# Moving the FFN input transposes out of the gate/up phase into the pair-forming step of the cross-attention phase, now a generator woven between matmuls, with a new DRAM layout for the forms

A Trainium2 kernel in Tile, reviewed for correctness before it was run.

## The reference

~~~python
import jax, jax.numpy as jnp
from jax import lax
import numpy as np
D_MODEL = 1024
BATCH = 1
SEQ = 2048
DEPTH = 1
DEC_BATCH = 8
DEC_SEQ = 16
PAST_LEN = 256
CHUNK = 64
N_PREV_CHUNKS = 8
ATT_PAST = N_PREV_CHUNKS * CHUNK
BAND = ATT_PAST + CHUNK
D_MIX = D_MODEL
D_ATT = D_MIX // 2
ATT_HEADS = 8
ATT_HEAD_DIM = D_ATT // ATT_HEADS
D_CONV = D_MIX - D_ATT
CONV_WIDTH = 31
REL_CLIP = 128
N_MEM = 256
MEM_HEADS = 4
MEM_HEAD_DIM = D_MODEL // MEM_HEADS
D_FF = -(-8 * D_MODEL // (3 * 256)) * 256
D_IN = 3 * D_ATT + 2 * D_CONV
EPS = 1e-6
NEG_INF = -1e30
kernel_name = "hybrid_streaming_encoder_step"
def rmsnorm(x, g):
    xf = x.astype(jnp.float32)
    y = xf * lax.rsqrt(jnp.mean(xf * xf, axis=-1, keepdims=True) + EPS)
    return (y * g.astype(jnp.float32)).astype(x.dtype)
def layernorm(x, g, b):
    xf = x.astype(jnp.float32)
    mu = jnp.mean(xf, axis=-1, keepdims=True)
    xc = xf - mu
    var = jnp.mean(xc * xc, axis=-1, keepdims=True)
    y = xc * lax.rsqrt(var + EPS) * g.astype(jnp.float32) + b.astype(jnp.float32)
    return y.astype(x.dtype)
def band_attention(q, k_ext, v_ext, key_valid, rel_bias):
    n_chunks = q.shape[1] // CHUNK
    qi = jnp.arange(CHUNK)[:, None]
    kj = jnp.arange(BAND)[None, :]
    dist = jnp.clip(qi + ATT_PAST - kj, -REL_CLIP, REL_CLIP) + REL_CLIP
    bias = rel_bias[:, dist].astype(jnp.float32)
    scale = ATT_HEAD_DIM ** -0.5
    def one_chunk(c):
        start = c * CHUNK
        qc = lax.dynamic_slice_in_dim(q, start, CHUNK, axis=1)
        kc = lax.dynamic_slice_in_dim(k_ext, start, BAND, axis=1)
        vc = lax.dynamic_slice_in_dim(v_ext, start, BAND, axis=1)
        valid = lax.dynamic_slice_in_dim(key_valid, start, BAND)
        s = jnp.einsum("bqhd,bkhd->bhqk", qc, kc, preferred_element_type=jnp.float32) * scale + bias
        s = jnp.where(valid[None, None, None, :], s, NEG_INF)
        p = jax.nn.softmax(s, axis=-1)
        return jnp.einsum("bhqk,bkhd->bqhd", p.astype(vc.dtype), vc)
    out = lax.map(one_chunk, jnp.arange(n_chunks))
    return jnp.moveaxis(out, 0, 1).reshape(q.shape)
def parallel_mixer(h, past_k, past_v, n_past_valid, keep, conv_buf,
                   w_in, rel_bias, conv_w, conv_b, cln_g, cln_b, w_out):
    B, T, _ = h.shape
    proj = h @ w_in
    q, k, v, u_val, u_gate = jnp.split(
        proj, [D_ATT, 2 * D_ATT, 3 * D_ATT, 3 * D_ATT + D_CONV], axis=-1)
    q = q.reshape(B, T, ATT_HEADS, ATT_HEAD_DIM)
    k = k.reshape(B, T, ATT_HEADS, ATT_HEAD_DIM)
    v = v.reshape(B, T, ATT_HEADS, ATT_HEAD_DIM)
    t_pad = (-T) % CHUNK
    pad = lambda a: jnp.pad(a, ((0, 0), (0, t_pad), (0, 0), (0, 0)))
    k_ext = jnp.concatenate([past_k, pad(k)], axis=1)
    v_ext = jnp.concatenate([past_v, pad(v)], axis=1)
    key_valid = jnp.concatenate([jnp.arange(ATT_PAST) >= ATT_PAST - n_past_valid,
                                 jnp.arange(T + t_pad) < T])
    att = band_attention(pad(q), k_ext, v_ext, key_valid, rel_bias)[:, :T]
    att = att.reshape(B, T, D_ATT)
    end = ATT_PAST + T
    new_k = k_ext[:, end - keep:end]
    new_v = v_ext[:, end - keep:end]
    u = u_val * jax.nn.sigmoid(u_gate)
    u_ext = jnp.concatenate([conv_buf, u], axis=1)
    c = lax.conv_general_dilated(
        u_ext, conv_w[:, None, :], window_strides=(1,), padding="VALID",
        dimension_numbers=("NWC", "WIO", "NWC"), feature_group_count=D_CONV) + conv_b
    c = jax.nn.silu(layernorm(c, cln_g, cln_b))
    new_conv = u_ext[:, -(CONV_WIDTH - 1):]
    y = jnp.concatenate([att, c], axis=-1) @ w_out
    return y, new_k, new_v, new_conv
def memory_kv(mem, g_mem, w_mk, w_mv):
    B = mem.shape[0]
    m = rmsnorm(mem, g_mem)
    mk = (m @ w_mk).reshape(B, N_MEM, MEM_HEADS, MEM_HEAD_DIM)
    mv = (m @ w_mv).reshape(B, N_MEM, MEM_HEADS, MEM_HEAD_DIM)
    return mk, mv
def memory_attention(h, mk, mv, w_mq, w_mo):
    B, T, _ = h.shape
    q = (h @ w_mq).reshape(B, T, MEM_HEADS, MEM_HEAD_DIM)
    s = jnp.einsum("bthd,bmhd->bhtm", q, mk, preferred_element_type=jnp.float32) * (MEM_HEAD_DIM ** -0.5)
    p = jax.nn.softmax(s, axis=-1)
    o = jnp.einsum("bhtm,bmhd->bthd", p.astype(mv.dtype), mv).reshape(B, T, D_MODEL)
    return o @ w_mo
def encoder_layer(x, past_k, past_v, n_past_valid, keep, conv_buf, mk, mv,
                  g_mix_pre, g_mix_post, w_in, rel_bias, conv_w, conv_b, cln_g, cln_b, w_out,
                  g_mem_pre, g_mem_post, w_mq, w_mo,
                  g_ffn_pre, g_ffn_post, w_gate, w_up, w_down):
    h = rmsnorm(x, g_mix_pre)
    y, new_k, new_v, new_conv = parallel_mixer(h, past_k, past_v, n_past_valid, keep, conv_buf,
                                               w_in, rel_bias, conv_w, conv_b, cln_g, cln_b, w_out)
    x = x + rmsnorm(y, g_mix_post)
    h = rmsnorm(x, g_mem_pre)
    x = x + rmsnorm(memory_attention(h, mk, mv, w_mq, w_mo), g_mem_post)
    h = rmsnorm(x, g_ffn_pre)
    f = (jax.nn.silu(h @ w_gate) * (h @ w_up)) @ w_down
    x = x + rmsnorm(f, g_ffn_post)
    return x, new_k, new_v, new_conv
def setup_inputs(seed: int = 0) -> dict:
    key = jax.random.key(seed)
    ks = iter(jax.random.split(key, 40))
    f32 = jnp.float32
    nrm = lambda shape, s: jax.random.normal(next(ks), shape, f32) * s
    gain = lambda shape: 1.0 + nrm(shape, 0.02)
    R = min(ATT_PAST, PAST_LEN)
    return {
        "x_prompt": nrm((BATCH, SEQ, D_MODEL), 1.0),
        "x_sample": nrm((DEC_BATCH, DEC_SEQ, D_MODEL), 1.0),
        "cache_att_k": nrm((DEPTH, DEC_BATCH, R, ATT_HEADS, ATT_HEAD_DIM), 1.0),
        "cache_att_v": nrm((DEPTH, DEC_BATCH, R, ATT_HEADS, ATT_HEAD_DIM), 1.0),
        "cache_conv": nrm((DEPTH, DEC_BATCH, CONV_WIDTH - 1, D_CONV), 0.5),
        "cache_mem_k": nrm((DEPTH, DEC_BATCH, N_MEM, MEM_HEADS, MEM_HEAD_DIM), 1.0),
        "cache_mem_v": nrm((DEPTH, DEC_BATCH, N_MEM, MEM_HEADS, MEM_HEAD_DIM), 1.0),
        "mem_prompt": nrm((BATCH, N_MEM, D_MODEL), 1.0),
        "g_mix_pre": gain((DEPTH, D_MODEL)),
        "g_mix_post": gain((DEPTH, D_MODEL)),
        "w_in": nrm((DEPTH, D_MODEL, D_IN), D_MODEL ** -0.5),
        "rel_bias": nrm((DEPTH, ATT_HEADS, 2 * REL_CLIP + 1), 0.1),
        "conv_w": nrm((DEPTH, CONV_WIDTH, D_CONV), CONV_WIDTH ** -0.5),
        "conv_b": nrm((DEPTH, D_CONV), 0.01),
        "cln_g": gain((DEPTH, D_CONV)),
        "cln_b": nrm((DEPTH, D_CONV), 0.01),
        "w_out": nrm((DEPTH, D_MIX, D_MODEL), D_MIX ** -0.5),
        "g_mem_pre": gain((DEPTH, D_MODEL)),
        "g_mem_post": gain((DEPTH, D_MODEL)),
        "g_mem_kv": gain((DEPTH, D_MODEL)),
        "w_mq": nrm((DEPTH, D_MODEL, D_MODEL), D_MODEL ** -0.5),
        "w_mk": nrm((DEPTH, D_MODEL, D_MODEL), D_MODEL ** -0.5),
        "w_mv": nrm((DEPTH, D_MODEL, D_MODEL), D_MODEL ** -0.5),
        "w_mo": nrm((DEPTH, D_MODEL, D_MODEL), D_MODEL ** -0.5),
        "g_ffn_pre": gain((DEPTH, D_MODEL)),
        "g_ffn_post": gain((DEPTH, D_MODEL)),
        "w_gate": nrm((DEPTH, D_MODEL, D_FF), D_MODEL ** -0.5),
        "w_up": nrm((DEPTH, D_MODEL, D_FF), D_MODEL ** -0.5),
        "w_down": nrm((DEPTH, D_FF, D_MODEL), D_FF ** -0.5),
    }
def reference(x_prompt, x_sample, cache_att_k, cache_att_v, cache_conv, cache_mem_k, cache_mem_v,
              mem_prompt, g_mix_pre, g_mix_post, w_in, rel_bias, conv_w, conv_b, cln_g, cln_b, w_out,
              g_mem_pre, g_mem_post, g_mem_kv, w_mq, w_mk, w_mv, w_mo,
              g_ffn_pre, g_ffn_post, w_gate, w_up, w_down):
    B, T_p, _ = x_prompt.shape
    Bs, T_s, _ = x_sample.shape
    R = cache_att_k.shape[2]
    keep_prompt = min(ATT_PAST, T_p)
    xp, xs = x_prompt, x_sample
    akp, avp, cvp, mkp, mvp, aks, avs, cvs = [], [], [], [], [], [], [], []
    for l in range(DEPTH):
        w = (g_mix_pre[l], g_mix_post[l], w_in[l], rel_bias[l], conv_w[l], conv_b[l], cln_g[l], cln_b[l],
             w_out[l], g_mem_pre[l], g_mem_post[l], w_mq[l], w_mo[l],
             g_ffn_pre[l], g_ffn_post[l], w_gate[l], w_up[l], w_down[l])
        zeros_kv = jnp.zeros((B, ATT_PAST, ATT_HEADS, ATT_HEAD_DIM), xp.dtype)
        zeros_conv = jnp.zeros((B, CONV_WIDTH - 1, D_CONV), xp.dtype)
        mk_p, mv_p = memory_kv(mem_prompt, g_mem_kv[l], w_mk[l], w_mv[l])
        xp, nk_p, nv_p, nc_p = encoder_layer(xp, zeros_kv, zeros_kv, 0, keep_prompt, zeros_conv,
                                             mk_p, mv_p, *w)
        past_pad = ((0, 0), (ATT_PAST - R, 0), (0, 0), (0, 0))
        pk = jnp.pad(cache_att_k[l], past_pad)
        pv = jnp.pad(cache_att_v[l], past_pad)
        xs, nk_s, nv_s, nc_s = encoder_layer(xs, pk, pv, R, R, cache_conv[l],
                                             cache_mem_k[l], cache_mem_v[l], *w)
        akp.append(nk_p); avp.append(nv_p); cvp.append(nc_p); mkp.append(mk_p); mvp.append(mv_p)
        aks.append(nk_s); avs.append(nv_s); cvs.append(nc_s)
    new_att_k_prompt = jnp.stack(akp, 0)
    new_att_v_prompt = jnp.stack(avp, 0)
    new_conv_prompt = jnp.stack(cvp, 0)
    new_mem_k_prompt = jnp.stack(mkp, 0)
    new_mem_v_prompt = jnp.stack(mvp, 0)
    new_att_k_sample = jnp.stack(aks, 0)
    new_att_v_sample = jnp.stack(avs, 0)
    new_conv_sample = jnp.stack(cvs, 0)
    return (xp, xs, new_att_k_prompt, new_att_v_prompt, new_conv_prompt, new_mem_k_prompt,
            new_mem_v_prompt, new_att_k_sample, new_att_v_sample, new_conv_sample)
_drawn_inputs = setup_inputs
def setup_inputs(seed=0):
    import zlib
    import numpy as np
    out = dict(_drawn_inputs(seed))
    spreads = {}
    factors = {'g_mix_pre': 2.788,
     'g_mix_post': 3.61,
     'rel_bias': 5.07,
     'conv_b': 3.786,
     'cln_g': 3.196,
     'cln_b': 6.872,
     'g_mem_pre': 4.542,
     'g_mem_post': 13.574,
     'g_mem_kv': 2.837,
     'g_ffn_pre': 11.198,
     'g_ffn_post': 22.425}
    for name, (base, spread) in spreads.items():
        noise = np.random.default_rng([zlib.crc32(name.encode()), seed]).standard_normal(out[name].shape)
        drawn = base * np.exp(spread * noise) if base else spread * noise
        out[name] = __import__('jax').numpy.asarray(drawn.astype(out[name].dtype))
    for name, factor in factors.items():
        out[name] = (out[name] * factor).astype(out[name].dtype)
    return out
~~~

## The kernel before

This version passed the check below.

Parts that the change does not touch are left out, as marked.

~~~python
from contextlib import ExitStack
from itertools import islice
import concourse.bass as bass
import concourse.tile as tile
from concourse import mybir
from concourse.masks import make_identity
F32 = mybir.dt.float32
F32R = mybir.dt.float32r
BF16 = mybir.dt.bfloat16
AF = mybir.ActivationFunctionType
ALU = mybir.AluOpType
AX = mybir.AxisListType
PSUM = bass.MemoryType.PSUM
DRAM = bass.MemoryType.DRAM
P = 128
D = 1024
KC = D // P
NPT = 16
S_TILE = 16
H = 8
DH = 64
MH = 4
NM = 256
CW = 31
HALO = CW - 1
NF = 22
DEC_B = 8
DEC_S = 16
PAST = 256
EPS = 1e-6
NEG = -1e30
RATE = 1.0
DEPTH = 2
WEIGH = (122, 124)
FROM = 2
F2 = 2
SLAST = NPT * (H - 1) + 4
MID = 4
TR0 = [12, 8]
MM = [12, 14, 4, 6]
HP = 100
HP2 = 200
GROUPS = [[[0, 1, 2], [3, 4, 5]], [[6, 7, 8], [9, 10, 11]], [[12, 13, 14], [15, S_TILE]]]
PAIRS = [[((t, 0), (t + 3, 0), P) for t in (0, 1, 2)], [((t, 0), (t + 3, 0), P) for t in (6, 7, 8)],
         [((12, 0), (14, 0), P), ((13, 0), (15, 0), P), ((S_TILE, 0), (S_TILE, 64), 64)]]
TFORM = (0, 5, 1, 2, 4, 6, 3)
BFORM = {0: ((1, 0, 0),), 1: ((1, 1, 1), (-1, 0, 1), (1, 0, 0)), 2: ((1, 1, 0),), 3: ((1, 1, 1), (-1, 0, 1)),
# ... lines 48 to 66 left out
class Region:
    def __init__(self):
        self.tags = {}
    def lay(self, arena, start, *entries):
# ... lines 71 to 75 left out
        return self
    def at(self, tag, kb, *places):
        self.tags[tag] = [[arena.find(int(o * 256)) for arena, offs in places for o in offs], int(kb * 256), 0]
        return self
# ... lines 80 to 106 left out
class Build:
    def __init__(self, tc, A, phases):
# ... lines 109 to 113 left out
        with ExitStack() as ctx:
# ... lines 115 to 118 left out
            if "cross" in phases:
                with ExitStack() as c:
                    self.gffn = self.flex(c, (1024, F32))
                    with ExitStack() as c2:
                        self.phase_cross(c2)
# ... lines 124 to 128 left out
    def early(self, ctx):
# ... lines 130 to 133 left out
        self.w = Region().lay(sbF, 0, ("wf", 4, 3)).lay(sbR, 72, ("wh", 4, 4), ("wl", 4, 4))
        self.psa = Region().lay(ps, 0, ("mm", 2, 4), ("tr", 4, 2))
        self.ap = (Region()
                   .lay(sbF, 12, ("gbc", 4, 1), ("xt", 4, 2), ("junk", 2, 1), ("ut", 3.1171875, 6))
                   .lay(sbF, 12, ("qhx", 1.5, 2), ("qlx", 1.5, 2), ("kxx", 0.5, 2), ("vo", 1, 3), ("ko", 2, 5))
                .lay(sbF, 44.75, ("us", 5.75, 1), ("cwt", 0.484375, 1), ("cvec", 0.0625, 1), ("half", 0.0625, 1))
                   .lay(fb, 0, ("ct", 3, 5), ("bst", 0.03125, 2), ("bmv", 0.03125, 2), ("ss", 0.03125, 6),
                        ("rstd", 0.03125, 6))
                   .lay(fa, 0, ("xn", 2, 2), ("z", 2, 2), ("th", 2, 1), ("sg", 1.5, 2),
# ... lines 143 to 154 left out
        self.kept = Region().lay(sbF, 0, ("attT", 32, 1), ("sums", 0.5, 1), ("attS", 2, 1))
        self.attT = self.t(self.kept, [P, 4, NPT * P], F32, "attT")
        self.sums = self.t(self.kept, [P, NPT, H], F32, "sums")
        self.attS = self.t(self.kept, [P, 4, P], F32, "attS")
        self.attention()
# ... lines 160 to 165 left out
    def flex(self, ctx, *parts):
        out = []
        for words, dt in parts:
            pool = ctx.enter_context(self.tc.tile_pool(name=self.nm("flex"), bufs=1, reuse_waits="tile"))
            out.append(Arena(pool.tile([P, words], dt, tag="flex", name=self.nm("flexb"))))
        return out if len(out) > 1 else out[0]
    def t(self, pool, shape, dt, tag, bufs=None):
        if isinstance(pool, Region):
            return pool.tile(shape, dt, tag)
        kw = {} if bufs is None else {"bufs": bufs}
        return pool.tile(shape, dt, tag=tag, name=self.nm(tag), **kw)
    def dram(self, name, shape, dt=F32):
        if name in self.A:
            return self.A[name]
        return self.t(self.dpool, shape, dt, name)
    def setup(self):
        nc, A = self.nc, self.A
        enter = lambda n, **kw: self.ctx.enter_context(self.tc.tile_pool(name=self.nm(n), bufs=1, **kw))
        self.const = enter("const")
        self.dpool = enter("dram", space=DRAM)
        sb, ps = enter("sb"), enter("ps", space=PSUM)
        self.sbF = Arena(sb.tile([P, 13120], F32, tag="f", name="sbf"))
        sbr = Arena(sb.tile([P, 22528], F32R, tag="r", name="sbr"))
        self.xctx = ExitStack()
        sx = self.xctx.enter_context(self.tc.tile_pool(name=self.nm("sx"), bufs=1))
        self.sbR = Joined(sbr, Arena(sx.tile([P, 5120], F32R, tag="x", name="sbx")))
        self.ps = Arena(ps.tile([P, 4096], F32, tag="p", name="psb"))
        self.ident = self.t(self.const, [P, P], F32, "ident")
        make_identity(nc, self.ident)
        self.mhalf = self.t(self.const, [P, 4], F32, "mhalf")
        nc.gpsimd.memset(self.mhalf[:, :], -0.5)
        self.f1s = self.dram("f1s", [P, KC, MH, NM])
        self.f2s = self.dram("f2s", [P, KC, D])
        self.qs = [self.dram(f"qs{i}", [2, P, NPT * P]) for i in range(4)]
        self.ks = [self.dram(f"ks{i}", [2, P, NPT * P]) for i in range(4)]
        self.vs = [self.dram(f"vs{i}", [P, 4, NPT, P]) for i in range(2)]
        self.cs = [self.dram(f"cs{i}", [P, 4 * P]) for i in range(NPT + 1)]
        self.x1 = [self.dram(f"x1_{i}", [P, D]) for i in range(NPT + 1)]
        self.x2 = [self.dram(f"x2_{i}", [P, D]) for i in range(NPT + 1)]
        self.hn = [self.dram(f"hn{g}", [P, 3, 7, 512]) for g in range(3)]
        self.af = [self.dram(f"af{g}", [P, NF // 2, 7, 3 * P]) for g in range(3)]
        self.vsamp = self.dram("vsampd", [P, 512])
    def bias_tables(self, pool):
        nc, A = self.nc, self.A
        fb = self.t(pool, [H, 768], F32, "fb")
        rv = self.t(pool, [H, 256], F32, "rv")
        nc.sync.dma_start(rv[:, :], A["rel_rev"])
        nc.vector.memset(fb[:, :511], 0.0)
        nc.vector.tensor_scalar(fb[:, :511], fb[:, :511], rv[:, 0:1], None, ALU.add)
        nc.vector.tensor_copy(fb[:, 511:767], rv[:, :])
        fd = self.t(self.dpool, [H, 768], F32, "fd")
        nc.sync.dma_start(fd[:, :767], fb[:, :767])
        yield
        toep = self.t(self.dpool, [H, P, 5 * P], F32, "toep")
        f0 = fd[0, :]
        nc.gpsimd.dma_start(toep[:, :, :], bass.AP(f0.tensor, f0.offset + 127, [[768, H], [-1, P], [1, 5 * P]]))
        self.toep = [toep[h] for h in range(H)]
    def rows(self, name, t):
        A = self.A
        if t == S_TILE:
            return A[name + "_sample"][:, :]
        return A[name + "_prompt"][t * P:(t + 1) * P, :]
    def wload(self, src, hi=None, lo=None):
        nc = self.nc
        wf = self.t(self.w, [P, D], F32, "wf")
        self.last_load = nc.sync.dma_start(wf[:, :], src)
        if hi is None:
            hi = self.t(self.w, [P, D], F32R, "wh")
            lo = self.t(self.w, [P, D], F32R, "wl")
        nc.scalar.copy(hi[:, :], wf[:, :])
        self.lo_engine.tensor_tensor(lo[:, :], wf[:, :], hi[:, :].bitcast(F32), ALU.subtract)
        return hi, lo
# ... lines 238 to 242 left out
    def mm3h(self, y, lh, ll, rh, rl, start, stop):
        nc = self.nc
        for x, (l, r) in enumerate(((lh, rh), (lh, rl), (ll, rh))):
            for o in range(2):
                nc.tensor.matmul(y[o], l, r[:, o * 512:(o + 1) * 512], start=start and x == 0,
                                 stop=stop and x == 2)
    def rstd(self, pool, ss, scale):
        nc = self.nc
        r = self.t(pool, [P, 1], F32, "rstd", 6)
        if scale is None:
            nc.gpsimd.tensor_scalar(r[:, :], ss, EPS, None, ALU.add)
        else:
            nc.gpsimd.tensor_scalar(r[:, :], ss, scale, EPS, ALU.mult, ALU.add)
        nc.gpsimd.tensor_tensor(r[:, :], r[:, :], self.mhalf[:, 0:1], ALU.pow)
        return r
    def rms(self, pool, src):
        nc = self.nc
        junk = self.t(pool, [P, D], BF16, "junk", 1)
        ss = self.t(pool, [P, 1], F32, "ss", 6)
        nc.scalar.activation(junk[:, :], src, AF.Square, accum_out=ss[:, :])
        return self.rstd(pool, ss[:, :], 1.0 / D)
    def prenorm(self, pool, pspool, xt, gbc, hi, lo, tag="tr", keep=False):
        nc = self.nc
        r = self.rms(pool, xt[:, :])
        h = self.t(pool, [P, D], F32, "hn", 1) if keep else xt
        nc.vector.scalar_tensor_tensor(h[:, :], xt[:, :], r[:, :], gbc[:, :], ALU.mult, ALU.mult)
        ps = self.t(pspool, [P, KC, P], F32, tag)
        for k in range(KC):
            nc.tensor.transpose(ps[:, k, :], h[:, k * P:(k + 1) * P], self.ident[:, :])
        nc.scalar.copy(hi, ps[:, :, :])
        nc.vector.tensor_tensor(lo, ps[:, :, :], hi.bitcast(F32), ALU.subtract)
    def prenorm_halves(self, pool, pspool, xt, gbc, hi, lo):
        nc = self.nc
        r = self.rms(pool, xt[:, :])
        nc.vector.scalar_tensor_tensor(xt[:, :], xt[:, :], r[:, :], gbc[:, :], ALU.mult, ALU.mult)
        for k0 in range(0, KC, 4):
            ps = self.t(pspool, [P, 4, P], F32, "tr")
            for k in range(4):
                nc.tensor.transpose(ps[:, k, :], xt[:, (k0 + k) * P:(k0 + k + 1) * P], self.ident[:, :])
            sl = slice(k0, k0 + 4)
            nc.scalar.copy(hi[:, sl, :], ps[:, :, :])
            nc.vector.tensor_tensor(lo[:, sl, :], ps[:, :, :], hi[:, sl, :].bitcast(F32), ALU.subtract)
    def postnorm(self, pool, y, xt, gbc, dst, dma=None, bufs=2):
        nc = self.nc
        r = self.rms(pool, y)
        o = self.t(pool, [P, D], F32, "po", bufs)
        nc.vector.scalar_tensor_tensor(o[:, :], y, r[:, :], gbc[:, :], ALU.mult, ALU.mult)
        nc.gpsimd.tensor_tensor(o[:, :], o[:, :], xt[:, :], ALU.add)
        nc.gpsimd.dma_start(dst, o[:, :])
    def finish(self, pool, y, xt, gbc, dst, parts, engine):
        nc = self.nc
        cols = [slice(x * D // parts, (x + 1) * D // parts) for x in range(parts)]
# ... lines 295 to 389 left out
    def phase_proj(self):
# ... lines 391 to 435 left out
        LOWP = 1000
# ... lines 437 to 491 left out
        def together(gens):
            while gens:
                for g in list(gens):
# ... lines 495 to 498 left out
                    yield
        def pairs(tiles, cts, first=0):
            norms = [conv_norm(t, cts, (first + x) * P) for x, t in enumerate(tiles)]
            return [together(norms[x:x + 2]) for x in range(0, len(norms), 2)]
# ... lines 503 to 506 left out
        for gi, subs in enumerate(GROUPS):
# ... lines 508 to 510 left out
            L = npr * P
# ... lines 512 to 665 left out
    def attention(self):
# ... lines 667 to 814 left out
        LT = 4
        LV = 6
# ... lines 817 to 959 left out
    def cross_sample(self, pool, ps_so, ps_p):
# ... lines 961 to 977 left out
        def load(src):
            wf = self.t(pool, [P, D], F32, "wf")
            nc.sync.dma_start(wf[:, :], src)
            return wf
        def transposed(src, dst, scale=1.0):
            th = self.t(pool, [P, KC, P], F32R, "sTh", 1)
            tl = self.t(pool, [P, KC, P], F32R, "sTl", 1)
# ... lines 985 to 1014 left out
        def clear():
            for s in (DEC_B - 2, DEC_B - 1):
                blank(s)
        def gather(dst, src, g):
            own, other = slice(g * 64, g * 64 + 64), slice(64 - g * 64, P - g * 64)
            nc.scalar.copy(dst[own], src[other])
# ... lines 1021 to 1052 left out
        for x, (s, half) in enumerate(jobs):
            kh, kl = next(ahead)
            cur = pd
            if half == 1 and s + 1 < DEC_B:
                pd = pad(s + 1, qT)
            if half == 0 and s % 4 == 0:
                sc = self.t(ps_so, [P, MH, NM], F32, "so")
            for k in range(4):
                kk = 4 * half + k
                for y, r in enumerate((kh, kl)):
                    nc.tensor.matmul(sc[:, kk // 2, :], cur[:, kk, :], r[:, k, :],
                                     start=s % 4 == 0 and kk % 4 == 0 and y == 0,
                                     stop=s % 4 == 3 and kk % 4 == 3 and y == 1, skip_group_check=True)
            if half == 1 and s % 4 == 3:
                gather(z, sc, s // 4)
            yield
        clear()
        nmx = self.t(pool, [P, MH], F32, "nmx", 1)
        nc.vector.tensor_reduce(nmx[:, :], z[:, :, :], axis=AX.X, op=ALU.max, negate=True)
        sm = self.t(pool, [P, MH], F32, "sm", 1)
        for h_ in range(MH):
            nc.scalar.activation(z[:, h_, :], z[:, h_, :], AF.Exp, bias=nmx[:, h_:h_ + 1], accum_out=sm[:, h_:h_ + 1])
        ri = self.t(pool, [P, MH], F32, "ri", 1)
        nc.vector.reciprocal(ri[:, :], sm[:, :])
        for h_ in range(MH):
            nc.vector.tensor_scalar(z[:, h_, :], z[:, h_, :], ri[:, h_:h_ + 1], None, ALU.mult)
        yield
        pT = []
# ... lines 1081 to 1087 left out
        for x, (s, b) in enumerate(jobs):
            vh, vl = next(ahead)
            cur = pd
            if b == 1 and s + 1 < DEC_B:
                pd = pad(s + 1, pT)
            if b == 0 and s % 4 == 0:
                o = self.t(ps_so, [P, MH, NM], F32, "so")
            for h_ in range(MH):
                hc = slice(h_ * NM, (h_ + 1) * NM)
                for y, r in enumerate((vh, vl)):
                    nc.tensor.matmul(o[:, h_, :], cur[:, 2 * h_ + b, :], r[:, hc],
                                     start=s % 4 == 0 and b == 0 and h_ % 2 == 0 and y == 0,
                                     stop=s % 4 == 3 and b == 1 and h_ % 2 == 1 and y == 1, skip_group_check=True)
            if b == 1 and s % 4 == 3:
                gather(of, flat(o), s // 4)
            yield
# ... lines 1104 to 1109 left out
        nc.sync.dma_start(xt[:, :], self.x1[S_TILE])
        self.postnorm(pool, flat(y), xt, gpost, self.x2[S_TILE], bufs=1)
    def phase_cross(self, ctx):
        nc, A = self.nc, self.A
        sbF, sbR = self.sbF, self.sbR
        fr = Joined(*self.flex(ctx, *[(1024, F32R)] * 11))
        pool = (Region().lay(sbF, 0, ("stg", 4, 3), ("gpre", 4, 1), ("junk", 2, 1), ("hn", 4, 1), ("xt", 4, 3))
                .lay(sbF, 34.5, ("gpost", 4, 1), ("z", 4, 2), ("po", 4, 1), ("ss", 0.015625, 6),
                     ("rstd", 0.015625, 6), ("nmx", 0.03125, 2), ("sm", 0.03125, 2), ("ri", 0.03125, 2))
                .at("sh", 4, (sbR, [44, 40, 24])).at("sl", 4, (sbR, [52, 48, 28]))
                .lay(sbF, 0, ("na", 4, 1), ("nb", 4, 1), ("nt", 4, 1)))
        for k, o in enumerate((56, 64, 80, 0, 8, 16, 72, 88)):
            pool.lay(sbR, o, (f"f1{k}h", 4, 1), (f"f1{k}l", 4, 1))
        spots = [(sbR, o) for o in (32, 36, 96, 100, 104)] + [(fr, 4 * i) for i in range(11)]
        for i, (arena, o) in enumerate(spots):
            pool.at(f"f2{i // 2}{'hl'[i % 2]}", 4, (arena, [o]))
        ps_t = ps_s = ps_y = (Region().at("y", 4, (self.ps, [4, 0])).lay(self.ps, 8, ("t", 4, 1), ("s", 4, 1)))
        self.lo_engine = nc.vector
        gpre = self.gain(pool, "g_mem_pre", "gpre")
        gpost = self.gain(pool, "g_mem_post", "gpost")
        def load(src, tag, engine=nc.vector):
            wf = self.t(pool, [P, D], F32, "stg")
            nc.sync.dma_start(wf[:, :], src)
            wh = self.t(pool, [P, D], F32R, tag + "h", 1)
            wl = self.t(pool, [P, D], F32R, tag + "l", 1)
            nc.scalar.copy(wh[:, :], wf[:, :])
            engine.tensor_tensor(wl[:, :], wf[:, :], wh[:, :].bitcast(F32), ALU.subtract)
            return wh, wl
        def norm(t):
            xt = self.t(pool, [P, D], F32, "xt", 4)
            nc.sync.dma_start(xt[:, :], self.x1[t])
            hh = self.t(pool, [P, KC, P], F32R, "sh", 3)
            hl = self.t(pool, [P, KC, P], F32R, "sl", 3)
            self.prenorm(pool, ps_t, xt, gpre, hh[:, :, :], hl[:, :, :], tag="t", keep=True)
            return xt, hh, hl
        def scores(hh, hl, where="s"):
            s = self.t(ps_s, [P, 2, 512], F32, where)
            for k in range(KC):
                self.mm3h(halves(s), hh[:, k, :], hl[:, k, :], f1[k][0], f1[k][1], k == 0, k == KC - 1)
            sv = s[:, :, :].rearrange("p a (h n) -> p (a h) n", n=NM)
            nmx = self.t(pool, [P, MH], F32, "nmx", 2)
            nc.vector.tensor_reduce(nmx[:, :], sv, axis=AX.X, op=ALU.max, negate=True)
            z = self.t(pool, [P, MH, NM], F32, "z", 2)
            sm = self.t(pool, [P, MH], F32, "sm", 2)
            for h in range(MH):
                self.last_exp = nc.scalar.activation(z[:, h, :], sv[:, h, :], AF.Exp, bias=nmx[:, h:h + 1],
                                                     accum_out=sm[:, h:h + 1])
            ri = self.t(pool, [P, MH], F32, "ri", 2)
            nc.vector.reciprocal(ri[:, :], sm[:, :])
            for h in range(MH):
                nc.vector.tensor_scalar(z[:, h, :], z[:, h, :], ri[:, h:h + 1], None, ALU.mult)
            return z
        def probs(z):
            pt = self.t(ps_t, [P, KC, P], F32, "t")
            for k in range(KC):
                nc.tensor.transpose(pt[:, k, :], z[:, k // 2, (k % 2) * P:(k % 2 + 1) * P], self.ident[:, :])
            ph = self.t(pool, [P, KC, P], F32R, "sh", 3)
            pl = self.t(pool, [P, KC, P], F32R, "sl", 3)
            nc.scalar.copy(ph[:, :, :], pt[:, :, :])
            self.last_split = nc.vector.tensor_tensor(pl[:, :, :], pt[:, :, :], ph[:, :, :].bitcast(F32), ALU.subtract)
            return ph, pl
        def values(t, xt, ph, pl):
            y = self.t(ps_y, [P, 2, 512], F32, "y")
            for k in range(KC):
                if t == NPT - 2 and k == MID:
                    self.last_probs = probs(z)
                self.mm3h(halves(y), ph[:, k, :], pl[:, k, :], f2[k][0], f2[k][1], k == 0, k == KC - 1)
            self.postnorm(pool, y[:, :, :].rearrange("p a b -> p (a b)"), xt, gpost, self.x2[t], bufs=1)
        gffn = self.gain(Region().at("gffn", 4, (self.gffn, [0])), "g_ffn_pre", "gffn")
        def natural(g, p):
            n = PAIRS[g][p][2]
            xa = self.t(pool, [P, 2, 512], F32, "na")[:n]
            xb = self.t(pool, [P, 2, 512], F32, "nb")[:n]
            tt = self.t(pool, [P, 2, 512], F32, "nt")[:n]
            dst = self.hn[g]
            for x, (t, r0) in zip((xa, xb), PAIRS[g][p][:2]):
                x2 = x.rearrange("p a b -> p (a b)")
                nc.sync.dma_start(x2, self.x2[t][r0:r0 + n, :])
                junk = self.t(pool, [P, D], BF16, "junk", 1)
                ss = self.t(pool, [P, 1], F32, "ss", 6)
                nc.scalar.activation(junk[:n, :], x2, AF.Square, accum_out=ss[:n, :])
                r = self.t(pool, [P, 1], F32, "rstd", 6)
                nc.gpsimd.tensor_scalar(r[:n, :], ss[:n, :], 1.0 / D, EPS, ALU.mult, ALU.add)
                nc.gpsimd.tensor_tensor(r[:n, :], r[:n, :], self.mhalf[:n, 0:1], ALU.pow)
                nc.vector.scalar_tensor_tensor(x2, x2, r[:n, :], gffn[:n, :], ALU.mult, ALU.mult)
            nc.gpsimd.tensor_tensor(tt[:, 0, :], xb[:, 0, :], xa[:, 0, :], ALU.subtract)
            nc.gpsimd.dma_start(dst[:n, p, 0:2, :], xa)
            nc.gpsimd.tensor_tensor(tt[:, 1, :], xb[:, 1, :], tt[:, 0, :], ALU.subtract)
            nc.gpsimd.dma_start(dst[:n, p, 4:6, :], tt)
            nc.gpsimd.tensor_tensor(xb[:, 0, :], xb[:, 1, :], xb[:, 0, :], ALU.subtract)
            nc.gpsimd.dma_start(dst[:n, p, 2:4, :], xb)
            nc.gpsimd.tensor_tensor(xa[:, 1, :], tt[:, 1, :], xa[:, 1, :], ALU.subtract)
            nc.gpsimd.dma_start(dst[:n, p, 6, :], xa[:, 1, :])
        self.natural = natural
        todo = [(g, p) for g in range(3) for p in range(3)]
        hq = {0: norm(0)}
        f1 = [load(self.f1s[:, k, :, :].rearrange("p h n -> p (h n)"), f"f1{k}",
                   nc.gpsimd if k in (1, 3, 5) else nc.vector) for k in range(KC)]
        hq[1] = norm(1)
        z = scores(*hq[0][1:], "y")
        f2 = []
        def more(n, event):
            with self.tc.issue_after(event.ins):
                for k in range(len(f2), min(len(f2) + n, KC)):
                    f2.append(load(self.f2s[:, k, :], f"f2{k}"))
        more(F2, self.last_exp)
        for t in range(NPT):
            pp = probs(z) if t < NPT - 1 else self.last_probs
            if t == 0:
                more(KC, self.last_split)
            if t + 1 < NPT:
                z = scores(*hq[t + 1][1:])
            if t + 2 < NPT:
                hq[t + 2] = norm(t + 2)
            values(t, hq.pop(t)[0], *pp)
            for g, p in list(todo):
                ready = all(x == S_TILE or x < t for x, _ in PAIRS[g][p][:2])
                if ready and t >= 4:
                    natural(g, p)
                    todo.remove((g, p))
                    break
        self.todo = todo
    def shift_caches(self, name, s):
        keep = PAST - DEC_S
        src = self.A["cache_att_" + name][s, DEC_S:, :]
        dst = self.A[f"new_att_{name}_sample"][s, :keep, :]
        order = [[512, keep], [PAST * 512, 2], [1, 512]]
        self.nc.sync.dma_start(bass.AP(dst.tensor, dst.offset, order), bass.AP(src.tensor, src.offset, order))
    def gate_up(self, ctx):
        nc, A = self.nc, self.A
        sbF, sbR = self.sbF, self.sbR
        t6h, t6l, w8, fx, af0, af1 = self.flex(ctx, (1536, F32R), (1536, F32R), (1024, F32R), (1536, F32), (2688, F32),
                                               (2688, F32))
        pool = (Region().at("wf", 4, (sbF, [12, 18, 46.5, 22]))
                .at("s", 2, (sbF, [26, 28, 38.5])).at("nat", 2, (sbF, [40.5, 42.5, 44.5]))
                .at("x1", 1.5, (sbF, [30, 31.5])).at("x2", 1.5, (sbF, [33, 34.5]))
                .at("x3", 1.5, (sbF, [36]), (fx, [0])).at("th", 1.5, (fx, [1.5, 3, 4.5]))
                .at("wh", 2, (sbR, [68, 72, 76, 80, 84, 88, 92, 104]), (w8, [0]))
                .at("wl", 2, (sbR, [70, 74, 78, 82, 86, 90, 94, 106]), (w8, [2]))
                .at("af", 10.5, (af0, [0]), (af1, [0])).at("t6h", 6, (t6h, [0])).at("t6l", 6, (t6l, [0])))
        for j, (oh, ol) in enumerate(((0, 6), (12, 18), (56, 62), (24, 30), (36, 42), (48, 96))):
            pool.at(f"t{j}h", 6, (sbR, [oh])).at(f"t{j}l", 6, (sbR, [ol]))
        ps_mm = ps_tr = Region().at("mm", 2, (self.ps, [8, 10, 0, 2, 4, 6])).at("tr", 2, (self.ps, [12, 14]))
        ts = [None] * 7
        def tform(g, j):
            hi = self.t(pool, [P, 4, 3 * P], F32R, f"t{j}h")
            lo = self.t(pool, [P, 4, 3 * P], F32R, f"t{j}l")
            for p in range(3):
                n = PAIRS[g][p][2]
                x = self.t(pool, [P, 512], F32, "nat")
                nc.sync.dma_start(x[:n, :], self.hn[g][:n, p, TFORM[j], :])
                ps = self.t(ps_tr, [P, 4, P], F32, "tr")
                for k in range(4):
                    nc.tensor.transpose(ps[:, k, :n], x[:n, k * P:(k + 1) * P], self.ident[:n, :n])
                c = slice(p * P, p * P + n)
                nc.scalar.copy(hi[:, :, c], ps[:, :, :n])
                nc.vector.tensor_tensor(lo[:, :, c], ps[:, :, :n], hi[:, :, c].bitcast(F32), ALU.subtract)
            return hi, lo
        def wforms(f):
            g = self.t(pool, [P, 2, 512], F32, "wf")
            u = self.t(pool, [P, 2, 512], F32, "wf")
            nc.sync.dma_start(g[:, :, :], A["w_gate"][f].rearrange("p (a b) -> p a b", a=2))
            self.last_load = nc.sync.dma_start(u[:, :, :], A["w_up"][f].rearrange("p (a b) -> p a b", a=2))
            hs = [self.t(pool, [P, 512], F32R, "wh") for _ in range(7)]
            ls = [self.t(pool, [P, 512], F32R, "wl") for _ in range(7)]
            tt = nc.gpsimd.tensor_tensor
            src = {0: g[:, 0, :], 2: g[:, 1, :], 5: u[:, 1, :], 3: u[:, 0, :]}
            for j in (4, 1, 6):
                src[j] = self.t(pool, [P, 512], F32, "s")[:, :]
            tt(src[4], u[:, 0, :], u[:, 1, :], ALU.add)
            tt(src[1], src[4], g[:, 0, :], ALU.subtract)
            tt(src[3], g[:, 0, :], u[:, 0, :], ALU.subtract)
            tt(src[6], g[:, 1, :], src[1], ALU.subtract)
            for j in range(7):
                nc.scalar.copy(hs[j][:, :], src[j])
                nc.vector.tensor_tensor(ls[j][:, :], src[j], hs[j][:, :].bitcast(F32), ALU.subtract)
            return [(h, l) for h, l in zip(hs, ls)]
        def product(ps, j, n, w, start):
            (wh, wl), (th, tl) = w[j], ts[j]
            for k in range(4):
                c = slice(k * P, (k + 1) * P)
                self.mm3(ps, wh[:, c], wl[:, c], th[:, k, :n], tl[:, k, :n], start and k == 0, k == 3,
                         skip_group_check=True)
        with self.tc.high_priority(offset=HP):
            w = wforms(0)
            for j in range(7):
                ts[j] = tform(0, j)
        for g in range(3):
            n = sum(p[2] for p in PAIRS[g])
            for fp in range(NF // 2):
                if g == 1 and fp in range(1, 9):
                    with self.tc.issue_after(self.last_load.ins):
                        self.shift_caches("kv"[fp % 2], (fp - 1) // 2 * 2)
                af = self.t(pool, [P, 7, 3 * P], F32, "af")
                for x in range(2):
                    f = 2 * fp + x
                    turn = f == NF - 1 and g < 2
                    nxt = []
                    def after(j):
                        if turn:
                            nxt.append(tform(g + 1, j))
                    a, b, c, d = [self.t(ps_mm, [P, 512], F32, "mm")[:, :n] for _ in range(4)]
                    x1 = self.t(pool, [P, 3 * P], F32, "x1")[:, :n]
                    x2 = self.t(pool, [P, 3 * P], F32, "x2")[:, :n]
                    x3 = self.t(pool, [P, 3 * P], F32, "x3")[:, :n]
                    tt, stt = nc.vector.tensor_tensor, nc.vector.scalar_tensor_tensor
                    product(a, 0, n, w, True)
                    nc.scalar.copy(x1, a)
                    product(b, 1, n, w, True)
                    after(0)
                    tt(x2, x1, b, ALU.add)
                    product(a, 2, n, w, False)
                    after(1)
                    th = self.t(pool, [P, 3 * P], F32, "th")[:, :n]
                    nc.scalar.activation(th, a, AF.Tanh, scale=0.5)
                    stt(th, th, 1.0, a, ALU.add, ALU.mult)
                    product(b, 3, n, w, False)
                    after(2)
                    tt(x1, x1, b, ALU.add)
                    product(c, 4, n, w, True)
                    after(3)
                    tt(x3, x1, c, ALU.add)
                    product(d, 5, n, w, True)
                    after(4)
                    tt(x1, x1, d, ALU.subtract)
                    dst = af[:, 0 if x == 0 else 2, :n]
                    stt(dst, th, 0.5, x1, ALU.mult, ALU.mult)
                    product(c, 6, n, w, False)
                    after(5)
                    after(6)
                    tt(x2, x2, c, ALU.add)
                    th = self.t(pool, [P, 3 * P], F32, "th")[:, :n]
                    nc.scalar.activation(th, x2, AF.Tanh, scale=0.5)
                    stt(th, th, 1.0, x2, ALU.add, ALU.mult)
                    dst = af[:, 3 if x == 0 else 5, :n]
                    stt(dst, th, 0.5, x3, ALU.mult, ALU.mult)
                    if turn:
                        ts[:] = nxt
                    if f < NF - 1 or g < 2:
                        w = wforms((f + 1) % NF)
                    if g == 0 and x == 1 and self.todo:
                        self.natural(*self.todo.pop(0))
                self.act_forms(af, g)
                nc.sync.dma_start(self.af[g][:, fp, :, :], af[:, :, :])
    def act_forms(self, af, g):
        nc = self.nc
        m = 3 * P if g < 2 else 2 * P
        tt = nc.gpsimd.tensor_tensor
        ea, oa, eb, ob = (af[:, i, :] for i in (0, 2, 3, 5))
        if g == 2:
            h = slice(2 * P + 64, 3 * P)
            s = slice(2 * P, 2 * P + 64)
            nc.gpsimd.tensor_copy(ea[:, h], eb[:, s])
            nc.gpsimd.tensor_copy(oa[:, h], ob[:, s])
            e = slice(2 * P, 3 * P)
            nc.gpsimd.tensor_copy(af[:, 4, e], ea[:, e])
            nc.gpsimd.tensor_copy(af[:, 6, e], oa[:, e])
        ea, oa, eb, ob = (v[:, :m] for v in (ea, oa, eb, ob))
        tt(af[:, 4, :m], eb, ob, ALU.add)
        tt(af[:, 1, :m], af[:, 4, :m], ea, ALU.subtract)
        tt(af[:, 3, :m], ea, eb, ALU.subtract)
        tt(af[:, 6, :m], oa, af[:, 1, :m], ALU.subtract)
    def down(self, ctx):
        nc, A = self.nc, self.A
        sbF, sbR = self.sbF, self.sbR
        fy = self.flex(ctx, *[(1024, F32)] * 17)
        pool = (Region().at("junk", 2, (sbF, [16])).at("wq", 2, (sbF, [12, 14, 18, 20, 26, 28]))
                .at("as", 3, (sbF, [0, 3, 6, 9]))
                .lay(sbF, 30, ("ss", 0.03125, 6), ("rstd", 0.03125, 6))
                .at("gpost", 4, (sbF, [34.5])).at("po", 4, (sbF, [22, 46.5])).at("xt", 4, (sbF, [38.5, 42.5]))
                .at("bh", 2, (sbR, [80, 84, 0, 4, 8, 12, 16, 20, 56, 60, 64, 24, 28, 32, 36, 40, 44]))
# ... lines 1381 to 1386 left out
        def bform(j, fp):
# ... lines 1388 to 1397 left out
            lo = self.t(pool, [P, 512], F32R, "bl")
            nc.scalar.copy(hi[:, :], acc[:, :])
            nc.vector.tensor_tensor(lo[:, :], acc[:, :], hi[:, :].bitcast(F32), ALU.subtract)
            return hi, lo
        def evict(j, g, p, ps):
            tt = nc.vector.tensor_tensor
            lo, hi = slice(0, 512), slice(512, D)
            if g == 2 and p == 2:
                t = S_TILE
                if j == 0:
                    ys[t] = y = self.t(pool, [P, D], F32, "y")
                    nc.scalar.copy(y[:, lo], ps[:, :])
                    nc.scalar.copy(y[:, hi], ps[:, :])
                else:
                    c = lo if j == 2 else hi
                    tt(ys[t][:, c], ys[t][:, c], ps[:, :], ALU.add)
                return [t] if j == 2 else []
            ta, tb = PAIRS[g][p][0][0], PAIRS[g][p][1][0]
            if j == 0:
                ys[ta] = self.t(pool, [P, D], F32, "y")
                nc.scalar.copy(ys[ta][:, lo], ps[:, :])
            elif j == 1:
                tt(ys[ta][:, hi], ys[ta][:, lo], ps[:, :], ALU.add)
            elif j == 3:
                ys[tb] = self.t(pool, [P, D], F32, "y")
                tt(ys[tb][:, lo], ys[ta][:, hi], ps[:, :], ALU.add)
            elif j == 4:
                tt(ys[tb][:, hi], ys[tb][:, lo], ps[:, :], ALU.add)
                tt(ys[ta][:, hi], ys[ta][:, hi], ps[:, :], ALU.add)
            elif j == 5:
                tt(ys[tb][:, lo], ys[tb][:, lo], ps[:, :], ALU.subtract)
                return [tb]
            elif j == 6:
                tt(ys[ta][:, hi], ys[ta][:, hi], ps[:, :], ALU.add)
            else:
                tt(ys[ta][:, lo], ys[ta][:, lo], ps[:, :], ALU.add)
                return [ta]
            return []
        order = (0, 1, 3, 4, 5, 6, 2)
        makers = [lambda j=j, fp=fp: bform(j, fp) for j in order for fp in range(NF // 2)]
        ahead = Ahead(makers, 0)
        nxt = [next(ahead) for _ in range(NF // 2)]
        for i, j in enumerate(order):
            w = nxt
# ... lines 1442 to 1469 left out
_ORDER = ["mem", "proj", "att", "cross", "ffn"]
_OUTS = [
# ... lines 1472 to 1517 left out
def kernel(**inputs):
# ... lines 1519 to 1522 left out
    for name, a in layout(inputs).items():
        arrays[f"in_{name}_dram"] = a
        A[name] = nc.dram_tensor(f"in_{name}_dram", a.shape, mybir.dt.from_np(a.dtype), kind="ExternalInput").ap()
    for i, (name, shape, _) in enumerate(_OUTS):
        A[name] = nc.dram_tensor(f"out_{i}_dram", shape, F32, kind="ExternalOutput").ap()
# ... lines 1528 to 1532 left out
~~~

## The change

The normalised FFN inputs are transposed once per token tile, before the seven pair forms are built, so `tform` no longer transposes each form on the tensor engine. `natural` becomes a generator whose steps are issued in the middle of `scores` and `values`, so its transposes fill gaps between matmuls. The forms are stored already transposed in `hn` as `[3, 7, P, 512]`. `tform` only loads them and splits them into high and low parts, with one third of the subtractions moved to GpSimd.

~~~diff
--- before.py
+++ after.py
@@ -201,9 +201,9 @@
         self.vs = [self.dram(f"vs{i}", [P, 4, NPT, P]) for i in range(2)]
         self.cs = [self.dram(f"cs{i}", [P, 4 * P]) for i in range(NPT + 1)]
         self.x1 = [self.dram(f"x1_{i}", [P, D]) for i in range(NPT + 1)]
         self.x2 = [self.dram(f"x2_{i}", [P, D]) for i in range(NPT + 1)]
-        self.hn = [self.dram(f"hn{g}", [P, 3, 7, 512]) for g in range(3)]
+        self.hn = [self.dram(f"hn{g}", [3, 7, P, 512]) for g in range(3)]
         self.af = [self.dram(f"af{g}", [P, NF // 2, 7, 3 * P]) for g in range(3)]
         self.vsamp = self.dram("vsampd", [P, 512])
     def bias_tables(self, pool):
         nc, A = self.nc, self.A
@@ -1141,11 +1141,14 @@
             hh = self.t(pool, [P, KC, P], F32R, "sh", 3)
             hl = self.t(pool, [P, KC, P], F32R, "sl", 3)
             self.prenorm(pool, ps_t, xt, gpre, hh[:, :, :], hl[:, :, :], tag="t", keep=True)
             return xt, hh, hl
+        side = iter(())
         def scores(hh, hl, where="s"):
             s = self.t(ps_s, [P, 2, 512], F32, where)
             for k in range(KC):
+                if k == 4:
+                    next(side, None)
                 self.mm3h(halves(s), hh[:, k, :], hl[:, k, :], f1[k][0], f1[k][1], k == 0, k == KC - 1)
             sv = s[:, :, :].rearrange("p a (h n) -> p (a h) n", n=NM)
             nmx = self.t(pool, [P, MH], F32, "nmx", 2)
             nc.vector.tensor_reduce(nmx[:, :], sv, axis=AX.X, op=ALU.max, negate=True)
@@ -1172,35 +1175,50 @@
             y = self.t(ps_y, [P, 2, 512], F32, "y")
             for k in range(KC):
                 if t == NPT - 2 and k == MID:
                     self.last_probs = probs(z)
+                elif k == MID:
+                    next(side, None)
                 self.mm3h(halves(y), ph[:, k, :], pl[:, k, :], f2[k][0], f2[k][1], k == 0, k == KC - 1)
             self.postnorm(pool, y[:, :, :].rearrange("p a b -> p (a b)"), xt, gpost, self.x2[t], bufs=1)
         gffn = self.gain(Region().at("gffn", 4, (self.gffn, [0])), "g_ffn_pre", "gffn")
-        def natural(g, p):
+        def natural(g, p, ps, tag):
             n = PAIRS[g][p][2]
-            xa = self.t(pool, [P, 2, 512], F32, "na")[:n]
-            xb = self.t(pool, [P, 2, 512], F32, "nb")[:n]
-            tt = self.t(pool, [P, 2, 512], F32, "nt")[:n]
-            dst = self.hn[g]
+            xa, xb, c = [self.t(pool, [P, D], F32, tg) for tg in ("na", "nb", "nt")]
             for x, (t, r0) in zip((xa, xb), PAIRS[g][p][:2]):
-                x2 = x.rearrange("p a b -> p (a b)")
-                nc.sync.dma_start(x2, self.x2[t][r0:r0 + n, :])
+                nc.sync.dma_start(c[:n, :], self.x2[t][r0:r0 + n, :])
                 junk = self.t(pool, [P, D], BF16, "junk", 1)
                 ss = self.t(pool, [P, 1], F32, "ss", 6)
-                nc.scalar.activation(junk[:n, :], x2, AF.Square, accum_out=ss[:n, :])
+                nc.scalar.activation(junk[:n, :], c[:n, :], AF.Square, accum_out=ss[:n, :])
                 r = self.t(pool, [P, 1], F32, "rstd", 6)
                 nc.gpsimd.tensor_scalar(r[:n, :], ss[:n, :], 1.0 / D, EPS, ALU.mult, ALU.add)
                 nc.gpsimd.tensor_tensor(r[:n, :], r[:n, :], self.mhalf[:n, 0:1], ALU.pow)
-                nc.vector.scalar_tensor_tensor(x2, x2, r[:n, :], gffn[:n, :], ALU.mult, ALU.mult)
-            nc.gpsimd.tensor_tensor(tt[:, 0, :], xb[:, 0, :], xa[:, 0, :], ALU.subtract)
-            nc.gpsimd.dma_start(dst[:n, p, 0:2, :], xa)
-            nc.gpsimd.tensor_tensor(tt[:, 1, :], xb[:, 1, :], tt[:, 0, :], ALU.subtract)
-            nc.gpsimd.dma_start(dst[:n, p, 4:6, :], tt)
-            nc.gpsimd.tensor_tensor(xb[:, 0, :], xb[:, 1, :], xb[:, 0, :], ALU.subtract)
-            nc.gpsimd.dma_start(dst[:n, p, 2:4, :], xb)
-            nc.gpsimd.tensor_tensor(xa[:, 1, :], tt[:, 1, :], xa[:, 1, :], ALU.subtract)
-            nc.gpsimd.dma_start(dst[:n, p, 6, :], xa[:, 1, :])
+                nc.vector.scalar_tensor_tensor(c[:n, :], c[:n, :], r[:n, :], gffn[:n, :], ALU.mult, ALU.mult)
+                yield True
+                for k0 in range(0, KC, 4):
+                    if k0 == 0 or tag == "tr":
+                        pt = self.t(ps, [P, KC if tag == "t" else 4, P], F32, tag)
+                    kb = k0 if tag == "t" else 0
+                    for k in range(4):
+                        nc.tensor.transpose(pt[:, kb + k, :n], c[:n, (k0 + k) * P:(k0 + k + 1) * P],
+                                            self.ident[:n, :n])
+                    v = x[:, k0 * n:(k0 + 4) * n].rearrange("p (k q) -> p k q", q=n)
+                    nc.scalar.copy(v, pt[:, kb:kb + 4, :n])
+            yield True
+            dst = self.hn[g][p]
+            h0, h1 = slice(0, 4 * n), slice(4 * n, 8 * n)
+            def put(first, src, count=2):
+                nc.gpsimd.dma_start(dst[first:first + count, :, :4 * n].rearrange("f p c -> p f c"),
+                                    src.rearrange("p (f c) -> p f c", f=count))
+            both = slice(0, 8 * n)
+            nc.gpsimd.tensor_tensor(c[:, h0], xb[:, h0], xa[:, h0], ALU.subtract)
+            put(0, xa[:, both])
+            nc.gpsimd.tensor_tensor(c[:, h1], xb[:, h1], c[:, h0], ALU.subtract)
+            put(4, c[:, both])
+            nc.gpsimd.tensor_tensor(xb[:, h0], xb[:, h1], xb[:, h0], ALU.subtract)
+            put(2, xb[:, both])
+            nc.gpsimd.tensor_tensor(xa[:, h1], c[:, h1], xa[:, h1], ALU.subtract)
+            put(6, xa[:, h1], 1)
         self.natural = natural
         todo = [(g, p) for g in range(3) for p in range(3)]
         hq = {0: norm(0)}
         f1 = [load(self.f1s[:, k, :, :].rearrange("p h n -> p (h n)"), f"f1{k}",
@@ -1223,10 +1241,11 @@
                 hq[t + 2] = norm(t + 2)
             values(t, hq.pop(t)[0], *pp)
             for g, p in list(todo):
                 ready = all(x == S_TILE or x < t for x, _ in PAIRS[g][p][:2])
-                if ready and t >= 4:
-                    natural(g, p)
+                if ready and 4 <= t < NPT - 2:
+                    side = natural(g, p, ps_t, "t")
+                    next(side)
                     todo.remove((g, p))
                     break
         self.todo = todo
     def shift_caches(self, name, s):
@@ -1256,15 +1275,14 @@
             lo = self.t(pool, [P, 4, 3 * P], F32R, f"t{j}l")
             for p in range(3):
                 n = PAIRS[g][p][2]
                 x = self.t(pool, [P, 512], F32, "nat")
-                nc.sync.dma_start(x[:n, :], self.hn[g][:n, p, TFORM[j], :])
-                ps = self.t(ps_tr, [P, 4, P], F32, "tr")
-                for k in range(4):
-                    nc.tensor.transpose(ps[:, k, :n], x[:n, k * P:(k + 1) * P], self.ident[:n, :n])
+                nc.sync.dma_start(x[:, :4 * n], self.hn[g][p, TFORM[j], :, :4 * n])
+                x = x[:, :4 * n].rearrange("p (k q) -> p k q", q=n)
                 c = slice(p * P, p * P + n)
-                nc.scalar.copy(hi[:, :, c], ps[:, :, :n])
-                nc.vector.tensor_tensor(lo[:, :, c], ps[:, :, :n], hi[:, :, c].bitcast(F32), ALU.subtract)
+                nc.scalar.copy(hi[:, :, c], x)
+                engine = nc.gpsimd if p == 2 else nc.vector
+                engine.tensor_tensor(lo[:, :, c], x, hi[:, :, c].bitcast(F32), ALU.subtract)
             return hi, lo
         def wforms(f):
             g = self.t(pool, [P, 2, 512], F32, "wf")
             u = self.t(pool, [P, 2, 512], F32, "wf")
@@ -1289,8 +1307,9 @@
             for k in range(4):
                 c = slice(k * P, (k + 1) * P)
                 self.mm3(ps, wh[:, c], wl[:, c], th[:, k, :n], tl[:, k, :n], start and k == 0, k == 3,
                          skip_group_check=True)
+        side = iter(())
         with self.tc.high_priority(offset=HP):
             w = wforms(0)
             for j in range(7):
                 ts[j] = tform(0, j)
@@ -1346,10 +1365,12 @@
                     if turn:
                         ts[:] = nxt
                     if f < NF - 1 or g < 2:
                         w = wforms((f + 1) % NF)
-                    if g == 0 and x == 1 and self.todo:
-                        self.natural(*self.todo.pop(0))
+                    if g == 0:
+                        if next(side, None) is None and self.todo:
+                            side = self.natural(*self.todo.pop(0), ps_tr, "tr")
+                            next(side)
                 self.act_forms(af, g)
                 nc.sync.dma_start(self.af[g][:, fp, :, :], af[:, :, :])
     def act_forms(self, af, g):
         nc = self.nc
~~~

## The check

The check is the build for the chip, then a run in the instruction-level simulator with its race detector on. The run must end, and the outputs must be finite and agree with the reference within bounds. The ways it can end:

A. it passes
B. a data race: two accesses to the same memory (SBUF, PSUM or DRAM) that nothing orders, a PSUM bank conflict among them
C. a semaphore race: a wait that different increments can meet, or an increment or clear that is not ordered with a wait and can change what the wait sees
D. deadlock or hang: instructions wait on each other for ever, whether the build finds the cycle, the simulator stops, or the run times out
E. NaN or inf turns up in an output or on the way
F. wrong values: finite, but they differ from the reference by more than the check allows
G. a read of memory that was never written or still holds another tile's data, or an access out of bounds
H. the build refuses the kernel: no space, an operand or instruction that the hardware rules do not allow, or a check of the builder such as low-precision accumulation
I. the chip stops the program with an error

## The review, before the run

**Generator steps against calls (least trusted).** `natural` has three yields: one after each of the two norms, and one before `dst = self.hn[g][p]`. A full run therefore takes four `next` calls.
- Call 1 loads and normalises the first tile.
- Call 2 transposes it, then loads and normalises the second tile.
- Call 3 transposes the second tile and stops at the bare `yield True`.
- Call 4 does the subtractions and all four `put` DMAs.

In the cross loop, creation makes call 1 with `next(side)`. Each later trip up to t=13 makes two calls: one at `if k == 4` in `scores` and one at `elif k == MID` in `values`. A generator created at the end of trip t is thus at call 3 when trip t+1 ends. If another pair is ready then, `side = natural(g, p, ps_t, "t")` replaces it without draining it. The old generator is discarded and its call 4 is never traced.

Readiness is `x == S_TILE or x < t`, with `4 <= t < NPT - 2`, that is t = 4 to 13:
- t=4 creates (0,0); t=5 creates (0,1), so (0,0) loses its stores.
- t=6 creates (0,2), so (0,1) loses its stores.
- t=7 creates (2,2), since both its entries are S_TILE, so (0,2) loses its stores.
- t=8 and 9 create nothing, and (2,2) finishes in `scores` of t=9.
- t=10, 11 and 12 create (1,0), (1,1) and (1,2), so the first two lose their stores.
- (1,2) gets calls 2 and 3 in t=13 and call 4 in `scores` of t=14, so it finishes.
- (2,0) and (2,1) stay in `todo`.

No `put` ever writes `hn[0]`, and `hn[1]` receives only its third pair. All five dropped pairs were already taken out of `todo` by `todo.remove((g, p))`, so `gate_up` cannot repair them. Right after `w = wforms(0)` it runs `ts[j] = tform(0, j)`, which loads `self.hn[0][p, TFORM[j], :, :4 * n]` for all three pairs. That DRAM tile has no writer at all. Dependency tracking cannot order a read after a write that was never emitted. The simulator fills unwritten memory with NaN.

**The consumer in gate_up.** `if next(side, None) is None and self.todo` replaces a generator only once it is exhausted. Two pairs at four calls each fit in the 22 values of `f` in group 0. This path is sound.

**PSUM.** Tag "t" (4 KiB at 8) is shared by `probs`, `prenorm` and `natural`. Tag "s" is at 12 and "y" at 4 and 0, so transposes issued inside an open accumulation go to other banks. In `gate_up`, "tr" at 12 and 14 is apart from every "mm" bank. A `[P, 4, P]` fp32 tile is 2 KiB, one slot. Safe.

**SBUF aliasing.** `na`, `nb` and `nt` lie over `stg`, whose last loads are issued at t=0. In `gate_up` they occupy 0–12 KiB, below `wf` at 12. `junk` at 16–18 fits between the `wf` slots at 12 and 18. Safe.

**Reuse of `c`.** The second load into `c` follows the first tile's transposes in program order, and Tile tracks that hazard. The `put` of `xa` precedes the overwrite of its upper half. Safe.

**Layout.** `x[:, k0 * n:(k0 + 4) * n]` stores chunk k, token q at `k * n + q`. Thus `h0` and `h1` are the two halves of D, as before. Forms 0–1, 4–5, 2–3 and 6 match the old slots. `tform` views `[P, 4n]` as `p k q`, which agrees for n=128 and n=64. Safe.

**Deadlock and engine rules.** Each injected transpose depends only on work already issued. GpSimd reads only SBUF in the new split. No hazard was found.

**Numerics.** The transpose moves ahead of the same subtractions, with no change in precision.

The unwritten `hn[0]` is the first fault. It could instead be reported as NaN downstream, or the builder could refuse a tile with no writer.

Chances: A 4%, B 2%, C 1%, D 3%, E 24%, F 3%, G 53%, H 9%, I 1%.
Forecast: G

## The result

The version produced NaN or inf.

~~~text
NonfiniteError: hn0_71_143 has 65536 nan elements, 100%
~~~

## The repair

A later version passed the same check. Against the failing version:

~~~diff
--- before.py
+++ after.py
@@ -1170,19 +1170,19 @@
             pl = self.t(pool, [P, KC, P], F32R, "sl", 3)
             nc.scalar.copy(ph[:, :, :], pt[:, :, :])
             self.last_split = nc.vector.tensor_tensor(pl[:, :, :], pt[:, :, :], ph[:, :, :].bitcast(F32), ALU.subtract)
             return ph, pl
         def values(t, xt, ph, pl):
             y = self.t(ps_y, [P, 2, 512], F32, "y")
             for k in range(KC):
                 if t == NPT - 2 and k == MID:
                     self.last_probs = probs(z)
-                elif k == MID:
+                if k == 6:
                     next(side, None)
                 self.mm3h(halves(y), ph[:, k, :], pl[:, k, :], f2[k][0], f2[k][1], k == 0, k == KC - 1)
             self.postnorm(pool, y[:, :, :].rearrange("p a b -> p (a b)"), xt, gpost, self.x2[t], bufs=1)
         gffn = self.gain(Region().at("gffn", 4, (self.gffn, [0])), "g_ffn_pre", "gffn")
         def natural(g, p, ps, tag):
             n = PAIRS[g][p][2]
             xa, xb, c = [self.t(pool, [P, D], F32, tg) for tg in ("na", "nb", "nt")]
             for x, (t, r0) in zip((xa, xb), PAIRS[g][p][:2]):
                 nc.sync.dma_start(c[:n, :], self.x2[t][r0:r0 + n, :])
@@ -1197,19 +1197,18 @@
                 for k0 in range(0, KC, 4):
                     if k0 == 0 or tag == "tr":
                         pt = self.t(ps, [P, KC if tag == "t" else 4, P], F32, tag)
                     kb = k0 if tag == "t" else 0
                     for k in range(4):
                         nc.tensor.transpose(pt[:, kb + k, :n], c[:n, (k0 + k) * P:(k0 + k + 1) * P],
                                             self.ident[:n, :n])
                     v = x[:, k0 * n:(k0 + 4) * n].rearrange("p (k q) -> p k q", q=n)
                     nc.scalar.copy(v, pt[:, kb:kb + 4, :n])
-            yield True
             dst = self.hn[g][p]
             h0, h1 = slice(0, 4 * n), slice(4 * n, 8 * n)
             def put(first, src, count=2):
                 nc.gpsimd.dma_start(dst[first:first + count, :, :4 * n].rearrange("f p c -> p f c"),
                                     src.rearrange("p (f c) -> p f c", f=count))
             both = slice(0, 8 * n)
             nc.gpsimd.tensor_tensor(c[:, h0], xb[:, h0], xa[:, h0], ALU.subtract)
             put(0, xa[:, both])
             nc.gpsimd.tensor_tensor(c[:, h1], xb[:, h1], c[:, h0], ALU.subtract)
~~~

## Which parts matter

Each of these was run through the same check:

- only the part of the repair at lines 1179 to 1179 (from `elif k == MID:`) of the failing version: produced NaN or inf, as before
- only the part of the repair at lines 1206 to 1206 (from `yield True`) of the failing version: passed the check

## Why

**The fault.** `natural` is now a generator, and its `put` calls, the only writers of `hn`, come after its last yield. It yields three times: at `yield True` after each of the two norms, and at the bare `yield True` before `dst = self.hn[g][p]`. Running it to the end takes four `next` calls. The cross loop gives it one call at creation (`next(side)`), then two per trip up to t=13: at `if k == 4` in `scores` and at `elif k == MID` in `values`. If the next trip creates a new generator, `side = natural(g, p, ps_t, "t")` overwrites the old one after only three calls. The old one stands at the bare yield and its subtractions and stores are never traced.

**Counted out.** After `values` in trip t, for t from 4 to 13, the first pair in `todo` whose tiles are each below t or `S_TILE` is created.
- t=4 creates (0,0), t=5 creates (0,1), t=6 creates (0,2), t=7 creates (2,2), whose entries are both `S_TILE`. Each of the first three is replaced one trip after its creation, so all three pairs of group 0 lose their stores.
- Trips 8 and 9 create nothing, so (2,2) reaches its fourth call in `scores` of t=9 and is stored.
- t=10, 11 and 12 create (1,0), (1,1) and (1,2). The first two are replaced. (1,2) gets its fourth call in `scores` of t=14.

`todo.remove((g, p))` has already struck off the five lost pairs, so `gate_up`, which handles only what remains in `todo`, cannot make them.

**The message.** No instruction in the program writes `hn[0]`. After `w = wforms(0)`, `gate_up` runs `ts[j] = tform(0, j)`, which loads `self.hn[0][p, TFORM[j], :, :4 * n]`. With n = 128 that is 128 × 512 = 65536 elements, one form of one pair out of 21. Memory never written holds NaN in the simulator, so such a load meets "65536 nan elements, 100%". The count fits this load exactly. The log does not say which form and pair was read first. Tile has no order to impose, because there is no write to wait for.

**The repair.** Removing the bare `yield True` joins the second tile's transposes with the subtractions and stores. The generator then ends on its third call, which falls in `values` of the trip after creation, before any replacement. The run of this part alone passed. It is a cure: the missing stores are now in the program. The callers in `gate_up` step until exhaustion, so one call fewer does not disturb them.

The change from `elif k == MID:` to `if k == 6:` is not part of the cure, and alone it still gave NaN. It moves the step later in `values` and no longer skips it at t = `NPT - 2`. Pairs are still replaced after three calls, since trips 5, 6 and 7 each had their two steps already. Draining the old generator before overwriting `side` would also supply the fourth call (not run).

**Not settled.** No run shows the five lost pairs one by one. The loss in `hn[1]` follows from the count, since the run stopped at `hn0`.

## On a chip

Yes. The stores for five pairs are absent from the program, so on a chip `tform` would load whatever those DRAM bytes held, and the FFN results for tiles 0 to 7, 9 and 10 would be computed from those bytes, with nothing in the program to flag it. This rests on the code; no run on a chip is shown.

## The review in hindsight

The review found the cause: it counted four calls against three, traced the replacements trip by trip, and named `hn[0]` as a tile with no writer, loaded first by `tform(0, j)`. It chose the wrong letter, G at 53% against E at 24%.

The step that went wrong is the end: "The unwritten `hn[0]` is the first fault. It could instead be reported as NaN downstream". It took case G, whose wording does cover memory never written, as if the read itself would be refused. In its first section it had written "The simulator fills unwritten memory with NaN". Here `hn` is a DRAM tile of its own, made in `setup` from `self.dram(f"hn{g}", [3, 7, P, 512])`. This never-written DRAM tile, read as `F32`, showed up as NaN, which is case E, and the report came on `hn0` itself.

The safe findings on PSUM, aliasing, layout and the `gate_up` consumer are consistent with the part run that passed with only the yield removed.

## What to carry to other kernels

When a function becomes a generator stepped from elsewhere, count its yields plus one against the `next` calls it gets before its handle is overwritten, in the trips where replacements come back to back. Work after the last yield reached is the work that vanishes, and here the dropped generators raised no error when the program was built. Check too whether the work list is marked done at creation or at completion. When a consumer reads an `F32` DRAM buffer whose writer was never emitted, expect NaN in that buffer in this simulator, and whatever the bytes held on a chip.
